# A change to a kernel

A Trainium2 kernel in Tile. Each change is traced through the code before it is run; then its result is given, and at the end why.

## The inputs

From the reference program:

~~~python
D_MODEL = 1024
BATCH = 1
SEQ = 256
DEPTH = 2
RMS_EPS = 1e-6
ROPE_THETA = 500000.0
SSD_HEAD_DIM = 64
SSD_D_INNER = D_MODEL
SSD_HEADS = SSD_D_INNER // SSD_HEAD_DIM
SSD_GROUPS = 4
SSD_D_STATE = 128
SSD_CONV = 4
SSD_CHUNK = 256
SSD_CONV_DIM = SSD_D_INNER + 2 * SSD_GROUPS * SSD_D_STATE
DIL_PAIRS = ((128, 1), (512, 4), (2048, 16))
DIL_HEAD_DIM = 64
DIL_HEADS_PER_GROUP = 8
DIL_HEADS = DIL_HEADS_PER_GROUP * len(DIL_PAIRS)
DIL_QKV = DIL_HEADS * DIL_HEAD_DIM
DIL_OUT = DIL_HEADS_PER_GROUP * DIL_HEAD_DIM
MOBA_HEAD_DIM = 64
MOBA_WIDTH = D_MODEL
MOBA_HEADS = MOBA_WIDTH // MOBA_HEAD_DIM
MOBA_BLOCK = 256
MOBA_TOPK = 3
MOBA_Q_CHUNK = 16
EVEN_IN_SIZES = (SSD_D_INNER, SSD_CONV_DIM, SSD_HEADS, DIL_QKV, DIL_QKV, DIL_QKV, DIL_OUT)
EVEN_IN = sum(EVEN_IN_SIZES)
EVEN_MIX = SSD_D_INNER + DIL_OUT
ODD_IN = 4 * MOBA_WIDTH
N_EVEN = (DEPTH + 1) // 2
N_ODD = DEPTH // 2
kernel_name = "hybrid_ssd_dilated_moba_trunk"
~~~

The reference program's inputs, by name, type and shape:

~~~text
x: float32 [1, 256, 1024]
even_norm_w: float32 [1, 1024]
even_w_in: float32 [1, 1024, 8208]
even_conv_w: float32 [1, 2048, 4]
even_conv_b: float32 [1, 2048]
even_dt_bias: float32 [1, 16]
even_a_log: float32 [1, 16]
even_d_skip: float32 [1, 16]
even_ssd_norm_w: float32 [1, 1024]
even_q_norm: float32 [1, 64]
even_k_norm: float32 [1, 64]
even_w_out: float32 [1, 1536, 1024]
odd_norm_w: float32 [1, 1024]
odd_w_in: float32 [1, 1024, 4096]
odd_q_norm: float32 [1, 64]
odd_k_norm: float32 [1, 64]
odd_w_out: float32 [1, 1024, 1024]
~~~

## The kernel

This version passes the check below. Parts that the changes do not touch are left out, as marked.

~~~python
import heapq
from collections import deque
from contextlib import ExitStack, contextmanager
import numpy as np
import concourse.bass as bass
import concourse.tile as tile
from concourse import mybir
from concourse._compat import with_exitstack
F32 = mybir.dt.float32
F32R = mybir.dt.float32r
AF = mybir.ActivationFunctionType
ALU = mybir.AluOpType
AX = mybir.AxisListType
PSUM = bass.MemoryType.PSUM
DRAM = bass.MemoryType.DRAM
D = 1024
S = 256
P = 128
NT = 2
KD = D // P
EPS = 1e-6
NSH = 16
NEV = 8208
Z0, XS0, B0, C0, DT0, Q0, K0, V0, G0 = 0, 1024, 2048, 2560, 3072, 3088, 4624, 6160, 7696
M_G0, M_G1, M_G2, M_CB, TRI, IDN, ROPE = 0, 384, 512, 640, 1024, 1280, 1408
NCONST = ROPE + 4 * 32
R_SSD, R_CB, R_QK, R_CW, R_DTB = 0, 8, 24, 28, 92
NROWS = 93
NWARM = 11
FIRST = 3
NK2, NP384, NRAW, NW, AHEAD = 15, 18, 3, 3, 2
ORDER0 = "q2 v0 k01_0 B C xs1 xs0 z1 dt q01_0 z0 v1 k2 k01_1 v2 q01_1 g".split()
ORDER1 = "q0 k0 v0 g0 q1 k1 v1 g1".split()
PARTS0, PARTS1 = ((0, 8), (8, 4)), ((0, 4), (4, 4))
def weight_tiles():
    def tok(w, cols, k0=0, nk=KD):
        return [(w, k0 + h, 4, 512, cols) for h in range(0, nk, 4)]
    def fm(w, c, n=512):
        return [(w, 0, 8, 256, [(c + h, 256)]) for h in range(0, n, 256)]
    i0, i1, o0, o1 = "even_w_in", "odd_w_in", "even_w_out", "odd_w_out"
    out = lambda w, parts: [t for k0, n in parts for c in range(2) for t in tok(w, [(512 * c, 512)], k0, n)]
    l0 = {"B": fm(i0, B0), "C": fm(i0, C0), "g": fm(i0, G0), "dt": []}
    for h in range(2):
        l0[f"xs{h}"], l0[f"z{h}"] = fm(i0, XS0 + 512 * h), fm(i0, Z0 + 512 * h)
    for n, b in (("q", Q0), ("k", K0)):
        l0[f"{n}2"] = tok(i0, [(b + 1024, 512)])
        for h in range(2):
            l0[f"{n}01_{h}"] = tok(i0, [(b + 256 * h, 256), (b + 512 + 256 * h, 256)])
    for g in range(3):
        l0[f"v{g}"] = tok(i0, [(V0 + 512 * g, 512)])
    l1 = {f"{n}{c}": tok(i1, [(1024 * j + 512 * c, 512)]) for j, n in enumerate("qkv") for c in range(2)}
    l1 |= {f"g{c}": fm(i1, 3072 + 512 * c) for c in range(2)}
    return ([t for n in ORDER0 for t in l0[n]] + out(o0, PARTS0) + [t for n in ORDER1 for t in l1[n]] + out(o1, PARTS1))
def laid_out(arrays):
    out = np.empty((len(weight_tiles()), P, 2048), np.float32)
    for i, (name, k0, nk, _, cols) in enumerate(weight_tiles()):
        w = np.asarray(arrays[name])[0, P * k0:P * (k0 + nk)]
        w = np.concatenate([w[:, c:c + n] for c, n in cols], axis=1)
        out[i] = w.reshape(nk, P, -1).transpose(1, 0, 2).reshape(P, 2048)
    return out
class View:
    def __init__(self, tile_, ap):
        self.tile, self.ap = tile_, ap
    def _on(self, ap):
        return View(self.tile, ap)
    @property
    def shape(self):
        return self.ap.shape
    def __getitem__(self, key):
        return self._on(self.ap[key])
    def rearrange(self, s, **k):
        return self._on(self.ap.rearrange(s, **k))
    def bitcast(self, dt):
        return self._on(self.ap.bitcast(dt))
    def unsqueeze(self, a):
        return self._on(self.ap.unsqueeze(a))
    def to_broadcast(self, shape):
        return self._on(self.ap.to_broadcast(shape))
    def pattern(self, offset, ap):
        return self._on(bass.AP(self.ap.tensor, self.ap.offset + offset, ap))
    def region(self):
        t = self.tile
        if t.whole:
            return slice(0, 1), np.zeros(1, np.int64)
        (pitch, np_), free = self.ap.ap[0], self.ap.ap[1:]
        p0, e0 = divmod(self.ap.offset, t.pitch)
        idx = np.array([e0])
        for st, n in free:
            if st:
                idx = (idx[:, None] + st * np.arange(n)[None, :]).ravel()
        return slice(p0 // 32, (p0 + np_ - 1) // 32 + 1), idx
    def place(self):
        ap = self.ap
        if self.tile.tag.name == "scratch":
            return ap
        return bass.AP(self.tile.buffer(ap.dtype), ap.offset, ap.ap)
class LogicalTile:
    def __init__(self, tag, whole):
        self.tag, self.whole = tag, whole
        self.pitch = tag.pitch
        n = 1 if whole else self.pitch
        self.last = np.full((1 if whole else 4, n), -1, np.int64)
        self.readers = []
        self.seq = len(tag.tiles)
        tag.tiles.append(self)
        self.users = 0
        self.end = 0.0
        self.slot = None
    def buffer(self, dt):
        return self.tag.buffer(self.slot, dt)
class Tag:
    def __init__(self, name, bufs):
        self.name, self.bufs, self.tiles = name, bufs, []
        self.next = 0
        self.free = [(0.0, i) for i in range(len(bufs))]
        self.views = {}
        self.pitch = bufs[0].shape[-1] if len(bufs[0].shape) == 2 else None
    def buffer(self, i, dt):
        if (i, dt) not in self.views:
            b = self.bufs[i]
            self.views[i, dt] = (b if b.dtype == dt else b.bitcast(dt)).tensor
        return self.views[i, dt]
class Op:
    __slots__ = ("engine", "method", "args", "kw", "preds", "succs", "tiles", "cost", "done", "prio", "left",
                 "ready", "start", "end", "seq", "lanes", "shape", "group")
class Recorder:
    def __init__(self, plan, name):
        self._plan, self._name = plan, name
    def __getattr__(self, method):
        return lambda *args, **kw: self._plan.record(self._name, method, args, kw)
def free_size(ap):
    n = 1
    for d in ap.shape[1:]:
        n *= d
    return n
class Plan:
    ENGINES = ("pe", "act", "dve", "pool", "sp")
    DMA_RATE = 330.0
    DMA_LATENCY = 2500.0
    LATENCY = {"pe": 110.0, "act": 60.0, "dve": 60.0, "pool": 110.0, "sp": 80.0}
    GAP = 12.0
    SWITCH = 150.0
    HOLD = 0.0
    def __init__(self, nc, sbuf, psum):
        self.nc, self.sbuf, self.psum = nc, sbuf, psum
        self.ops, self.tags, self.groups = [], {}, []
        self.delay, self.earliest = 0, 0.0
        for e in self.ENGINES:
            setattr(self, e, Recorder(self, e))
    def tag(self, name, bufs, n, dt, space):
        if name not in self.tags:
            pool = {"sb": self.sbuf, "ps": self.psum}[space]
            self.tags[name] = Tag(name, [pool.tile([128, n], dt, name=f"{name}_{i}") for i in range(bufs)])
        return self.tags[name]
    def tile(self, shape, name, bufs=1, n=None, dt=F32, space="sb"):
        size = 1
        for d in shape[1:]:
            size *= d
        tag = self.tag(name, bufs, n or size, dt, space)
        t = LogicalTile(tag, space == "ps")
        v = View(t, tag.bufs[0][:shape[0], :size])
        if len(shape) == 3:
            v = v.rearrange("p (a b) -> p a b", a=shape[1])
        elif len(shape) == 4:
            v = v.rearrange("p (a b c) -> p a b c", a=shape[1], b=shape[2])
        return v
    def scratch(self, ap):
        tag = Tag("scratch", [ap])
        return View(LogicalTile(tag, True), ap)
    @contextmanager
    def group(self):
        first = len(self.ops)
        yield
        self.groups.append([op.seq for op in self.ops[first:] if op.engine == "pe"])
    @contextmanager
    def later(self, n):
        self.delay += n
        yield
        self.delay -= n
    @contextmanager
    def not_before(self, ns):
        self.earliest = ns
        yield
        self.earliest = 0.0
    def record(self, engine, method, args, kw):
        op = Op()
        op.engine, op.method, op.args, op.kw = engine, method, args, kw
# ... lines 188 to 190 left out
        op.group = None
        outs = [args[0]] + ([kw["accum_out"]] if kw.get("accum_out") is not None else [])
        if method == "tensor_tensor_reduce":
            outs.append(args[7])
        ins = [a for a in list(args[1:]) + [v for k, v in kw.items() if k != "accum_out"]
               if isinstance(a, View) and not any(a is o for o in outs)]
        preds, tiles = set(), []
        for v in ins:
            self.touch(op, v, False, preds, tiles)
        for v in outs:
            if isinstance(v, View):
                self.touch(op, v, True, preds, tiles)
        preds.discard(-1)
        preds.discard(op.seq)
        op.preds, op.tiles, op.succs = preds, tiles, []
        for t in tiles:
            t.users += 1
        op.cost, op.done = self.price(op, outs, ins)
        self.ops.append(op)
    def touch(self, op, v, write, preds, tiles):
        t = v.tile
# ... lines 212 to 218 left out
        mask = np.zeros(t.last.shape, bool)
        mask[q, idx] = True
# ... lines 221 to 253 left out
        views = list(ins) + list(outs)
# ... lines 255 to 302 left out
        todo, now, order = len(ops), 0.0, []
# ... lines 304 to 410 left out
        for tag, tiles in need.items():
# ... lines 412 to 420 left out
    def take(self, tiles):
        for t in sorted({t for t in tiles if t.slot is None}, key=lambda t: t.seq):
            if t.tag.name == "scratch":
                continue
            f = min(t.tag.free)
            t.tag.free.remove(f)
            t.slot = f[1]
    def emit(self, tc):
        order = self.order()
        eng = {"pe": self.nc.tensor, "act": self.nc.scalar, "dve": self.nc.vector, "pool": self.nc.gpsimd,
               "sp": self.nc.sync}
        real = lambda a: a.place() if isinstance(a, View) else a
        with tc.manual_schedule():
            for op in order:
                getattr(eng[op.engine], op.method)(*[real(a) for a in op.args],
                                                   **{k: real(v) for k, v in op.kw.items()})
def host_constants():
    c = np.zeros((P, NCONST), np.float32)
    p = np.arange(P)[:, None]
    j = np.arange(S)[None, :]
    def blocks(valid):
        lo = valid(p, j[:, :P])
        hi = valid(p + P, j)
        return np.concatenate([lo, hi], axis=1)
# ... lines 445 to 469 left out
def trunk_kernel(ctx: ExitStack, tc: tile.TileContext, x, tiles_host, dtw_host, norms, xt_host, params, bparams, consts, causal_mask, out):
    nc = tc.nc
    pool = ctx.enter_context(tc.tile_pool(name="sb", bufs=1))
    dram = ctx.enter_context(tc.tile_pool(name="dr", bufs=1, space=DRAM))
    psum = ctx.enter_context(tc.tile_pool(name="ps", bufs=1, space=PSUM))
    plan = Plan(nc, pool, psum)
    pe, act, dve, gps, sp = plan.pe, plan.act, plan.dve, plan.pool, plan.sp
    count = [0]
    def sb(shape, dt=F32, tag=None, bufs=1, name=None):
        count[0] += 1
        return plan.tile(shape, tag or f"{name}_{count[0]}", bufs, dt=dt)
    def k2():
        return sb([P, 512], tag="k2", bufs=NK2)
    def p384():
        return sb([P, 384], tag="p", bufs=NP384)
    def pst(tag, shape=(P, 512)):
        tag, bufs = ("acc", 3) if tag == "acc" else ("x", 5)
        return plan.tile(shape, tag, bufs, n=512, space="ps")
    heads8 = lambda v: v.rearrange("p (h e) -> p h e", h=8)
    two = lambda v: v.rearrange("p (f s) -> p f s", f=2)
# ... lines 490 to 493 left out
        _, _, nk, n, _ = specs[i]
# ... lines 495 to 498 left out
        for size in pieces:
# ... lines 500 to 507 left out
        for size in pieces:
# ... lines 509 to 513 left out
    def weights():
        i = wpos[0]
        wpos[0] += 1
        while len(wq) < min(i + AHEAD + 1, len(specs)):
            load_split()
        return wq[i]
# ... lines 520 to 528 left out
    def load_x(t):
        for h in range(2):
            xt[t, h] = k2()
            sp.dma_start(xt[t, h], xv[:, t, 512 * h:512 * h + 512])
    def rstd_pow(dst, src, scale, eps=None):
        gps.tensor_scalar(dst, src, scale, EPS if eps is None else eps, ALU.mult, ALU.add)
        gps.tensor_tensor(dst, dst, nhalf[:, :src.shape[-1]], ALU.pow)
    class Rows:
        def __init__(self, of):
            self.of, self.r, self.eps = of, [None] * NT, [None] * NT
    ncol = sb([P, 2 * KD], name="ncol")
    all1 = sb([P, P], name="all1")
    def rms(t, rows):
        ssq = sb([P, 2], tag="ssqx", bufs=2)
        for h in range(2):
            act.activation(k2(), xt[t, h], AF.Square, accum_out=ssq[:, h:h + 1])
        r = sb([P, 3], tag="rx", bufs=4)
        dve.tensor_tensor(r[:, 0:1], ssq[:, 0:1], ssq[:, 1:2], ALU.add)
        rstd_pow(r[:, 1:2], r[:, 0:1], 1.0 / D)
        dve.tensor_scalar(r[:, 2:3], r[:, 0:1], EPS / D, EPS * EPS, ALU.mult, ALU.add)
        rows.r[t], rows.eps[t] = r[:, 1:2], r[:, 2:3]
    def along_tokens(cols):
        n = len(cols)
        d = sb([P, 512], tag="k2", bufs=NK2)
        for i, c in enumerate(cols):
            dve.tensor_scalar(d[:, P * i:P * i + P], ident, c, None, ALU.mult)
        rp = pst("s")
        pe.matmul(rp[:, :P * n], all1, d[:, :P * n], start=True, stop=True)
        return rp
    def split_scaled(hi, lo, src, col):
        act.activation(hi, src, AF.Copy, scale=col)
        dve.scalar_tensor_tensor(lo, src, col, hi.bitcast(F32), ALU.mult, ALU.subtract)
    def enter(t, h, layer):
        tp = pst("t", (P, 4, P))
        for i in range(4):
            pe.transpose(tp[:, i, :], xt[t, h][:, P * i:P * i + P], ident)
        for i in range(4):
            k, ts_ = 4 * h + i, slice(P * t, P * t + P)
            split_scaled(xh[:, k, ts_], xl[:, k, ts_], tp[:, i, :], ncol[:, KD * layer + k:KD * layer + k + 1])
    def mm3(acc, a, b, first, last):
        pe.matmul(acc, a[0], b[0], start=first, stop=False)
        pe.matmul(acc, a[0], b[1], start=False, stop=False)
        pe.matmul(acc, a[1], b[0], start=False, stop=last)
    blocks = lambda v: v.rearrange("p (i b) -> p b i", b=2)
    def proj_tok(rows_of, t_first=False, perm=False):
        accs = [pst("acc") for _ in range(NT)]
        w = {}
# ... lines 576 to 589 left out
    def proj_fm():
        acc = pst("acc", (P, 2, S))
        wh, wl = weights()
        for f in range(2):
            fs = slice(P * f, P * f + P)
            for k in range(KD):
                first, last = k == 0, k == KD - 1
                pe.matmul(acc[:, f, :], wh[:, k, fs], xh[:, k, :], start=first, stop=False)
                pe.matmul(acc[:, f, :], wh[:, k, fs], xl[:, k, :], start=False, stop=False)
                pe.matmul(acc[:, f, :], wl[:, k, fs], xh[:, k, :], start=False, stop=last)
        return acc
    def silu_fm(scale=None):
        acc = proj_fm()
        if scale is not None:
            a = two(k2())
            dve.tensor_tensor(a, acc, scale.unsqueeze(1).to_broadcast([P, 2, S]), ALU.mult)
            acc = a
        th = two(k2())
        act.activation(th, acc, AF.Tanh, scale=0.5)
        g = two(k2())
        dve.scalar_tensor_tensor(g, th, 1.0, acc, ALU.add, ALU.mult)
        return g
    def split(src):
        hi, lo = (sb([P, S], F32R, tag="mix", bufs=24) for _ in range(2))
        act.copy(hi, src)
        dve.tensor_tensor(lo, src, hi.bitcast(F32), ALU.subtract)
        return hi, lo
    def out_proj(mix, parts, finish, by_column=(), halves=False):
        accs, half_accs, nk = {}, [], len(mix)
        for k0, n in parts:
            w = {}
            last = k0 + n == nk
            def run(t, c, k, cols=slice(0, 512)):
                h, l = mix[k]
                ts_ = slice(P * t, P * t + P)
                wh, wl = w[c, (k - k0) // 4]
                kk = (k - k0) % 4
                mm3(accs[t, c], (h[:, ts_], l[:, ts_]), (wh[:, kk, cols], wl[:, kk, cols]), k == 0, k == nk - 1)
            def run_halves(k, hf):
                accs[NT - 1, 1] = half_accs[hf]
                run(NT - 1, 1, k, slice(256 * hf, 256 * hf + 256))
            if not last:
                for c in range(2):
                    for i in range(n // 4):
                        w[c, i] = weights()
                        for t in range(NT):
                            split_up = halves and (t, c) == (NT - 1, 1)
                            if k0 + i == 0:
                                if split_up:
                                    half_accs += [pst("o", (P, 256)) for _ in range(2)]
                                else:
                                    accs[t, c] = pst("o" if (t, c) == (1, 1) else "acc")
                            for k in range(k0 + 4 * i, k0 + 4 * i + 4):
                                if split_up:
# ... lines 644 to 647 left out
            else:
# ... lines 649 to 657 left out
                for hf in range(2 if halves else 0):
                    for k in range(k0, nk):
                        run_halves(k, hf)
                    finish(NT - 1, 1, half_accs[hf], hf)
    state, done, posts = {}, set(), []
    def settle():
        for item in list(posts):
            name, deps, fn = item
            if item in posts and deps <= done:
                posts.remove(item)
                fn()
                done.add(name)
                settle()
    def run_steps(steps, order, after=lambda i: None):
        for i, n in enumerate(order):
            fn = steps[n]
            fn()
            done.add(n)
            after(i)
            settle()
        assert not posts
# ... lines 679 to 682 left out
    nw4 = sb([P, 8], name="nw4")
    dcol = sb([P, 8], name="dcol")
    rope = []
    cmask = cst[:, M_G0:M_G0 + 384]
    ones = cst[:, TRI + P:TRI + P + 1]
    tri = cst[:, TRI:TRI + P]
    full1 = cst[:, TRI + P:TRI + 2 * P]
    def small_params():
        rows = sb([NROWS, P], name="rows")
        sp.dma_start(rows, params)
        sp.dma_start(cst[:, ROPE:], consts[:, ROPE:])
        sp.dma_start(bp, bass.AP(bparams.tensor, bparams.offset, [[0, P], [1, 160]]))
        tp = pst("t")
        pe.transpose(tp[:, :NROWS], rows, ident[:NROWS, :NROWS])
        dve.tensor_copy(pc, tp[:, :NROWS])
# ... lines 698 to 703 left out
        dv = bp[:, 16:32].rearrange("p (b h) -> p b h", h=2)
        dve.tensor_copy(dcol[0:64, :], dv[0:64, :, 0])
        dve.tensor_copy(dcol[64:128, :], dv[64:128, :, 1])
        for i in range(4):
            tab = sb([P, 2, NT, 16], name=f"rope{i}")
            for j in range(2):
                c0 = ROPE + 64 * (i % 2) + 32 * j
                src = cst[:, c0:c0 + 32].rearrange("p (t c) -> p t c", t=NT)
                wsl = bp[:, 32 + 32 * i + 16 * j:48 + 32 * i + 16 * j]
                gps.tensor_tensor(tab[:, j], src, wsl.unsqueeze(1).to_broadcast([P, NT, 16]), ALU.mult)
            rope.append(tab)
    def dt_path():
        with plan.not_before(24000.0):
            sp.dma_start(flat(dtw), dtw_host)
        act.copy(dthl[:, :, 0:16], dtw)
        dve.tensor_tensor(dthl[:, :, 16:32], dtw, dthl[:, :, 0:16].bitcast(F32), ALU.subtract)
        negA = sb([P, 16], name="negA")
        act.activation(negA, bp[:, 0:16], AF.Exp)
        acc = pst("o")
        for k in range(KD):
            pe.matmul(acc[:32, :S], dthl[:, k, :], xh[:, k, :], start=k == 0, stop=False)
            pe.matmul(acc[:32, :S], dthl[:, k, :], xl[:, k, :], start=False, stop=k == KD - 1)
        dtf = sb([32, S], name="dtf")
        act.activation(dtf, acc[:32, :S], AF.Identity, bias=pc[0:32, R_DTB:R_DTB + 1])
        tp = pst("o", (P, NT, 256))
        for t in range(NT):
            pe.transpose(tp[:, t, 0:32], dtf[:, P * t:P * t + P], ident[:32, :32])
        u, au, e, s, s2, q = (sb([P, 32], name=n) for n in ("u", "au", "e", "sr", "s2", "qq"))
        ut = u.rearrange("p (t h) -> p t h", t=NT)
        dve.tensor_copy(ut, tp[:, :, 0:16])
        dve.tensor_tensor(ut, ut, tp[:, :, 16:32], ALU.add)
        dve.scalar_tensor_tensor(au, u, -1.0, u, ALU.mult, ALU.max)
        act.activation(e, au, AF.Exp, scale=-1.0)
        dve.tensor_scalar(s, e, 2.0, None, ALU.add)
        dve.reciprocal(s, s)
        dve.tensor_tensor(s, s, e, ALU.mult)
        dve.tensor_tensor(s2, s, s, ALU.mult)
        dve.tensor_scalar(q, s2, 1.0 / 17, None, ALU.mult)
        for c in (15, 13, 11, 9, 7, 5, 3):
            dve.scalar_tensor_tensor(q, q, 1.0 / c, s2, ALU.add, ALU.mult)
        dve.scalar_tensor_tensor(q, q, 1.0, s, ALU.add, ALU.mult)
        dve.tensor_scalar(u, u, 0.0, None, ALU.max)
        dt = sb([P, NT, 16], name="dt")
        dve.scalar_tensor_tensor(flat(dt), q, 2.0, u, ALU.mult, ALU.add)
        a = sb([P, NT, 16], name="a")
        dve.scalar_tensor_tensor(a, dt, -1.0, negA.unsqueeze(1).to_broadcast([P, NT, 16]), ALU.mult, ALU.mult)
        cp = pst("o")
        pe.matmul(cp[:, 0:16], tri, a[:, 0, :], start=True, stop=True)
        pe.matmul(cp[:, 16:32], full1, a[:, 0, :], start=True, stop=False)
        pe.matmul(cp[:, 16:32], tri, a[:, 1, :], start=False, stop=True)
        cs = sb([P, NT, 16], name="cs")
        ncs = sb([P, NT, 16], name="ncs")
        dve.tensor_copy(flat(cs), cp[:, :32])
        dve.tensor_scalar(ncs, cs, -1.0, None, ALU.mult)
        tp = pst("o")
        for t in range(NT):
            pe.transpose(tp[:16, P * t:P * t + P], cs[:, t, :], ident)
        csr = sb([16, S], name="csr")
        dve.tensor_copy(csr, tp[:16, :S])
        cd = plan.scratch(dram.tile([16, S], F32, name="cd", tag="cd"))
        sp.dma_start(cd, csr)
        state.update(dt=dt, ncs=ncs, cd=cd)
    def conv_block(i):
        acc = proj_fm()
        xc = two(k2())
        for f in range(2):
            b = 2 * i + f
            w = lambda k: pc[:, R_CW + 16 * k + b:R_CW + 16 * k + b + 1]
            act.activation(xc[:, f, :], acc[:, f, :], AF.Identity, bias=pc[:, R_CB + b:R_CB + b + 1], scale=w(3))
            for k in (2, 1, 0):
                d = 3 - k
                dve.scalar_tensor_tensor(xc[:, f, d:], acc[:, f, :S - d], w(k), xc[:, f, d:], ALU.mult, ALU.add)
        th = two(k2())
        outs = [p384() for _ in range(2)]
        act.activation(th, xc, AF.Tanh, scale=0.5)
        for f in range(2):
            dve.scalar_tensor_tensor(outs[f][:, :S], th[:, f, :], 1.0, xc[:, f, :], ALU.add, ALU.mult)
        return outs
    def conv_step(name, i):
        def fn():
            state[name] = conv_block(i) + conv_block(i + 1)
        return fn
    def cb():
        cbm = []
        for g in range(4):
            Bg, Cg = state["B"][g], state["C"][g]
            cp = pst("s")
            pe.matmul(cp[:, 0:256], Bg[:, 0:P], Cg[:, 0:S], start=True, stop=True)
            pe.matmul(cp[:, 256:384], Bg[:, P:S], Cg[:, P:S], start=True, stop=True)
            m = p384()
            dve.tensor_tensor(m, cp[:, :384], cst[:, M_CB:M_CB + 384], ALU.mult)
            cbm.append(m)
        state["cbm"] = cbm
    def xs_tok(hf):
        def fn():
            xs, dt = state[f"xs{hf}"], state["dt"]
            out = []
            for t in range(NT):
                tp = pst("t")
                for b in range(4):
                    pe.transpose(tp[:, P * b:P * b + P], xs[b][:, P * t:P * t + P], ident)
                xd = heads8(k2())
                dve.tensor_tensor(xd, heads8(tp), dt[:, t, 8 * hf:8 * hf + 8].unsqueeze(2).to_broadcast([P, 8, 64]),
                                  ALU.mult)
                out.append(xd)
            state[f"xdt{hf}"] = out
        return fn
    def z_step(hf):
        def fn():
            state[f"z{hf}"] = [silu_fm() for _ in range(2)]
        return fn
    def ssd(hf):
        def fn():
            xs, xdt, gates, ncs, cd = (state[n] for n in (f"xs{hf}", f"xdt{hf}", f"z{hf}", "ncs", "cd"))
            ysq = sb([P, NT, 2], name=f"ysq{hf}")
            sqs, ys = [], []
            for bb in range(4):
                b, gg = 4 * hf + bb, bb // 2
                g = 2 * hf + gg
                if bb % 2 == 0:
                    csb = sb([P, 4, S], tag="qkT", bufs=4)
                    sp.dma_start(csb, cd.pattern(4 * g * S, [[0, P], [S, 4], [1, S]]))
                ms = []
                for h in (2 * b, 2 * b + 1):
                    m = p384()
                    for sl, st in ((slice(0, 256), 0), (slice(256, 384), 1)):
                        dve.tensor_scalar(m[:, sl], csb[:, h % 4, P * st:], ncs[:, st, h:h + 1], 0.0, ALU.add, ALU.min)
                    act.activation(m, m, AF.Exp)
                    dve.tensor_tensor(m, m, state["cbm"][g], ALU.mult)
                    ms.append(m)
                yp = pst("s")
                with plan.group():
                  for st, (c0, n, l0) in enumerate(((0, 256, 0), (256, 128, 128))):
                    for j in range(2):
                        pe.matmul(yp[64 * j:64 * j + 64, l0:l0 + n], xdt[st][:, 2 * bb + j, :], ms[j][:, c0:c0 + n],
                                  start=st == 0, stop=st == 1)
                y = xs[bb][:, :S]
                dve.scalar_tensor_tensor(y, y, dcol[:, b:b + 1], yp[:, :S], ALU.mult, ALU.add)
                dve.tensor_tensor(y, y, gates[bb // 2][:, bb % 2, :], ALU.mult)
                sq = p384()[:, :S]
                act.activation(sq, y, AF.Square)
                sqs.append(sq)
                ys.append(y)
                if bb % 2:
                    dve.tensor_tensor(sq, sqs[bb - 1], sq, ALU.add)
                    qp = pst("o")
                    for t in range(NT):
                        pe.matmul(qp[:, t:t + 1], sq[:, P * t:P * t + P], ones, start=True, stop=True)
                    dve.tensor_copy(ysq[:, :, gg], qp[:, 0:2])
            rstd_pow(flat(ysq), flat(ysq), 1.0 / (256 * 16))
            ybc = two(along_tokens([ysq[:, t, gg:gg + 1] for gg in range(2) for t in range(NT)]))
            for bb in range(4):
                b = 4 * hf + bb
                y = ys[bb]
                dve.scalar_tensor_tensor(y, y, nw4[:, b:b + 1], ybc[:, bb // 2, :], ALU.mult, ALU.mult)
                state["mix", b] = split(y)
        return fn
    def qk_chunk(kind, rows, t_first=False, norm=slice(0, 0)):
        accs = proj_tok(rows, t_first)
        T = sb([P, 4, S], tag="qkT", bufs=4)
        tab, rs = rope[kind], []
        for t in range(NT):
            acc = accs[t]
            raw = heads8(k2())
            act.copy(flat(raw), acc)
            sq = heads8(k2())
            act.activation(flat(sq), acc, AF.Square)
            r = sb([P, 8], tag="rq", bufs=12)
            dve.tensor_reduce(r, sq, AX.X, ALU.add)
            rstd_pow(r, r, 1.0 / 64, rows.eps[t])
            rs.append(r)
            h = slice(0, 8) if kind % 2 else norm
            n = h.stop - h.start
            if n:
                dve.tensor_tensor(raw[:, h, :], raw[:, h, :], r[:, h].unsqueeze(2).to_broadcast([P, n, 64]), ALU.mult)
            t1 = sb([P, 8, 16], tag="t1", bufs=2)
            t2 = sb([P, 8, 16], tag="t2", bufs=2)
            dve.tensor_tensor(t1, raw[:, :, 0:16], tab[:, 0, t, :].unsqueeze(1).to_broadcast([P, 8, 16]), ALU.mult)
            pitch = raw.ap.ap[0][0]
            swapped = raw.pattern(8, [[pitch, P], [64, 8], [-8, 2], [1, 8]])
            dve.tensor_tensor(t2.rearrange("p h (i e) -> p h i e", i=2), swapped,
                              tab[:, 1, t, :].rearrange("p (i e) -> p i e", i=2).unsqueeze(1).to_broadcast([P, 8, 2, 8]),
                              ALU.mult)
            dve.tensor_tensor(raw[:, :, 0:16], t1, t2, ALU.add)
            tp = pst("t", (P, 4, P))
            for i in range(4):
                pe.transpose(tp[:, i, :], flat(raw)[:, P * i:P * i + P], ident)
            act.activation(T[:, :, P * t:P * t + P], tp, AF.Copy, scale=qkcol[:, kind:kind + 1])
        return T, rs
    TILES = ((0, slice(0, 128)), (1, slice(128, 384)))
    BLOCKS = ((0, slice(0, 128)), (1, slice(128, 256)))
    def scores(q, k, j, mask, stats, dilated=False):
        (qT, qr), (kT, _) = q, k
        sps, pts = [pst("s") for _ in range(2)], [p384() for _ in range(2)]
        parts = BLOCKS if dilated else TILES
        with plan.group():
            for t, sl in parts:
                for i in range(2):
                    a, b = (v[64 * i:64 * i + 64, j // 2, :] for v in (qT, kT))
                    if dilated:
                        pe.matmul(sps[i][:, sl], blocks(a)[:, t], blocks(b)[:, t], start=True, stop=True)
                    else:
                        pe.matmul(sps[i][:, sl], a[:, P * t:P * t + P], b[:, 0:P * t + P], start=True, stop=True)
        for i in range(2):
            for t, sl in parts:
                mn, den = stats[i][t]
                dve.tensor_tensor_reduce(pts[i][:, sl], sps[i][:, sl], mask[:, 0:128] if dilated else mask[:, sl],
                                         1.0 if dilated else qr[t][:, j + i:j + i + 1], 3e38, ALU.add, ALU.min, mn)
                act.activation(pts[i][:, sl], pts[i][:, sl], AF.Exp, bias=mn, scale=-1.0, accum_out=den)
        return pts
    def p_transposed(pt, c, dilated=False):
        n = 2 if dilated else 3
        for t, sl in BLOCKS if dilated else TILES:
            dve.tensor_scalar(pt[:, sl], pt[:, sl], c[t], 0.5, ALU.mult, ALU.mult)
        tp = pst("t")
        for i in range(n):
            pe.transpose(tp[:, P * i:P * i + P], pt[:, P * i:P * i + P], ident)
        pT = p384()
        act.copy(pT[:, :P * n], tp[:, :P * n])
        return pT
    def pv(op, pTs, vs, first, last, dilated=False):
        for kt, (c0, n, l0) in enumerate(((0, 128, 0), (128, 128, 0)) if dilated else ((0, 256, 0), (256, 128, 128))):
            for j in range(2):
                o = op[64 * j:64 * j + 64, :]
                o = blocks(o)[:, kt] if dilated else o[:, l0:l0 + n]
                pe.matmul(o, vs[j][kt], pTs[j][:, c0:c0 + n], start=first and kt == 0, stop=last and kt == 1)
    def v_chunk(rows, perm=False):
        accs = proj_tok(rows, perm=perm)
        vt = []
        for t in range(NT):
            v = heads8(k2())
            if rows.r[t] is None:
                act.copy(flat(v), accs[t])
            else:
                act.activation(flat(v), accs[t], AF.Copy, scale=rows.r[t])
            vt.append(v)
        return vt
    def gate_out(op, g2):
        o = p384()[:, :S]
        dve.tensor_tensor(o, op, g2, ALU.mult)
        return split(o)
    masks = {0: cst[:, M_G0:M_G0 + 384]}
    masks[1], masks[2] = (cst[:, m:m + 128] for m in (M_G1, M_G2))
    pts, s0, sd, coef = {}, {}, {}, {}
    for hf in range(2):
        s0[hf] = sb([P, NT, 8], name=f"s0{hf}")
        sd[hf] = [sb([P, 2, 8], name=f"s{g}{hf}") for g in (1, 2)]
    def slot_scores(g, pr, q, k, j):
        hf, c = pr // 2, 2 * (pr % 2)
        st = s0[hf] if g == 0 else sd[hf][g - 1]
        views = [[(st[:, t, c + i:c + i + 1], st[:, t, 4 + c + i:5 + c + i]) for t in range(2)] for i in range(2)]
        pts[g, pr] = scores(q, k, j, masks[g], views, g > 0)
    def merge(hf):
        def fn():
            tok = plan.scratch(dram.tile([S, 8], F32, name=f"tok{hf}", tag=f"tok{hf}"))
            blk = plan.scratch(dram.tile([S, 8], F32, name=f"blk{hf}", tag=f"blk{hf}"))
            mine = sb([P, 2, 8], name=f"mine{hf}")
            theirs = {"tok": sb([P, NT, 8], name=f"in_tok{hf}"), "blk": sb([P, 2, 8], name=f"in_blk{hf}")}
            sp.dma_start(tok.pattern(0, [[8, P], [8 * P, NT], [1, 8]]), s0[hf])
            sp.dma_start(theirs["blk"], tok.pattern(0, [[16, P], [8, 2], [1, 8]]))
            a, b = sd[hf]
            dve.tensor_tensor(mine[:, :, 0:4], a[:, :, 0:4], b[:, :, 0:4], ALU.min)
            e = [sb([P, 2, 4], name=f"e{g}{hf}") for g in range(2)]
            t = sb([P, 2, 4], name=f"t{hf}")
            for g in range(2):
                dve.tensor_tensor(e[g], mine[:, :, 0:4], sd[hf][g][:, :, 0:4], ALU.subtract)
                act.activation(e[g], e[g], AF.Exp)
            dve.tensor_tensor(mine[:, :, 4:8], e[0], a[:, :, 4:8], ALU.mult)
            dve.tensor_tensor(t, e[1], b[:, :, 4:8], ALU.mult)
            dve.tensor_tensor(mine[:, :, 4:8], mine[:, :, 4:8], t, ALU.add)
            sp.dma_start(blk.pattern(0, [[16, P], [8, 2], [1, 8]]), mine)
            sp.dma_start(theirs["tok"], blk.pattern(0, [[8, P], [8 * P, NT], [1, 8]]))
            for side, own in (("tok", s0[hf]), ("blk", mine)):
                ot = theirs[side]
                m, eo, et, z = (sb([P, 2, 4], name=f"{n}{side}{hf}") for n in ("m", "eo", "et", "z"))
                dve.tensor_tensor(m, own[:, :, 0:4], ot[:, :, 0:4], ALU.min)
                for x_, y_ in ((eo, own), (et, ot)):
                    dve.tensor_tensor(x_, m, y_[:, :, 0:4], ALU.subtract)
                    act.activation(x_, x_, AF.Exp)
                dve.tensor_tensor(z, eo, own[:, :, 4:8], ALU.mult)
                dve.tensor_tensor(et, et, ot[:, :, 4:8], ALU.mult)
                dve.tensor_tensor(z, z, et, ALU.add)
                dve.reciprocal(z, z)
                dve.tensor_tensor(eo, eo, z, ALU.mult)
                if side == "tok":
                    coef[0, hf] = eo
                else:
                    for g in range(2):
                        dve.tensor_tensor(e[g], e[g], eo, ALU.mult)
                        coef[g + 1, hf] = e[g]
        return fn
    def dil_pair(pr):
        def fn():
            op = pst("o")
            todo = []
            for g in range(3):
                cf, c = coef[g, pr // 2], 2 * (pr % 2)
                pTs = [p_transposed(pts[g, pr][j], [cf[:, t, c + j:c + j + 1] for t in range(2)], g > 0)
                       for j in range(2)]
                vs = [[state[f"v{g}"][t][:, 2 * pr + j, :] for t in range(NT)] for j in range(2)]
                todo.append((pTs, vs, g == 0, g == 2, g > 0))
            with plan.group():
                for args in todo:
                    pv(op[:, :S], *args)
            o = p384()[:, :S]
            act.copy(o, op[:, :S])
            state["o", pr] = o
        return fn
    def dil_gate(pr):
        def fn():
            o = state["o", pr]
            dve.tensor_tensor(o, o, state["g"][pr // 2][:, pr % 2, :], ALU.mult)
            state["mix", 8 + pr] = split(o)
        return fn
    def qk_step(name, kind, **kw):
        def fn():
            state[name] = qk_chunk(kind, now["x"], **kw)
        return fn
    def v_step(name, perm=False):
        def fn():
            state[name] = v_chunk(now["x"], perm)
        return fn
    def g_step(name):
        def fn():
            state[name] = [silu_fm(now["scale"]) for _ in range(2)]
        return fn
    def scores01(s):
        def fn():
            for pr in range(2):
                for g in range(2):
                    slot_scores(g, 2 * s + pr, state[f"q01_{s}"], state[f"k01_{s}"], 4 * g + 2 * pr)
        return fn
    def scores2(s):
        def fn():
            for pr in (2 * s, 2 * s + 1):
                slot_scores(2, pr, state["q2"], state["k2"], 2 * pr)
        return fn
    steps0 = {
        "B": conv_step("B", 4),
        "C": conv_step("C", 6),
        "xs0": conv_step("xs0", 0),
        "xs1": conv_step("xs1", 2),
        "z0": z_step(0),
        "z1": z_step(1),
        "q01_0": qk_step("q01_0", 0, norm=slice(4, 8)),
        "k01_0": qk_step("k01_0", 1),
        "q01_1": qk_step("q01_1", 0, norm=slice(4, 8)),
        "k01_1": qk_step("k01_1", 1),
        "q2": qk_step("q2", 0, norm=slice(0, 8)),
        "k2": qk_step("k2", 1),
        "v0": v_step("v0"),
        "v1": v_step("v1", True),
        "v2": v_step("v2", True),
        "g": g_step("g"),
        "dt": dt_path,
    }
    steps1 = {}
    for c in range(2):
# ... lines 1062 to 1064 left out
        steps1[f"g{c}"] = g_step(f"G{c}")
    warm = k2()
    dve.memset(warm, 0.0)
    wp = pst("o")
    for _ in range(NWARM):
        pe.matmul(wp[:, 0:128], warm[:, 0:128], warm[:, 0:128], start=True, stop=True)
    dve.memset(all1, 1.0)
    act.activation(k2()[:, :8], nhalf, AF.Copy, scale=1.0)
    sp.dma_start(ncol, norms)
    xf = [two(k2()) for _ in range(4)]
    entry = [tuple(sb([P, S], F32R, tag="mix", bufs=24) for _ in range(2)) for _ in range(KD)]
    def load_xf(j):
        sp.dma_start(flat(xf[j]), xt_host[j])
        for f in range(2):
            k = 2 * j + f
            split_scaled(*entry[k], xf[j][:, f, :], ncol[:, k:k + 1])
# ... lines 1081 to 1083 left out
    load_split([lambda: load_xf(3)])
    sp.dma_start(ident, consts[:, IDN:IDN + P])
    first, normal = Rows(lambda k: entry[k]), Rows(lambda k: (xh[:, k, :], xl[:, k, :]))
    with plan.later(60):
# ... lines 1088 to 1093 left out
    with plan.later(120):
        for t in range(NT):
            rms(t, first)
    now = {"x": first, "scale": None}
    def normalise():
        rp = along_tokens(first.r)
        for j in range(4):
            for f in range(2):
                k = 2 * j + f
                dve.scalar_tensor_tensor(xf[j][:, f, :], xf[j][:, f, :], ncol[:, k:k + 1], rp[:, :S], ALU.mult, ALU.mult)
            hs = xh[:, 2 * j:2 * j + 2, :]
            act.copy(hs, xf[j])
            dve.tensor_tensor(xl[:, 2 * j:2 * j + 2, :], xf[j], hs.bitcast(F32), ALU.subtract)
    def switch(n):
        if n == FIRST - 2:
            normalise()
            with plan.not_before(21000.0):
                sp.dma_start(cst[:, :IDN], consts[:, :IDN])
        if n == FIRST - 1:
            now["x"] = normal
    both = lambda n: {f"{n}0", f"{n}1"}
    posts += [
# ... lines 1116 to 1120 left out
        ("s01_0", {"q01_0", "k01_0"}, scores01(0)),
        ("s2_0", {"q2", "k2"}, scores2(0)),
        ("m0", {"s01_0", "s2_0"}, merge(0)),
        ("pair0", {"m0", "v0", "v1", "v2"}, dil_pair(0)),
# ... lines 1125 to 1130 left out
    ] + [(f"gate{i}", {f"pair{i}", "g"}, dil_gate(i)) for i in range(4)
    ]
    run_steps(steps0, ORDER0, switch)
    for t in range(NT):
        load_x(t)
    later = Rows(lambda k: (xh[:, k, :], xl[:, k, :]))
    def add_x(t, c, acc):
        dve.tensor_tensor(xt[t, c], xt[t, c], acc, ALU.add)
        enter(t, c, 1)
        if c == 1:
            rms(t, later)
    out_proj([state["mix", k] for k in range(12)], PARTS0, add_x, (0, 1))
    rp = along_tokens(later.r)
    scale = k2()[:, :S]
    act.copy(scale, rp[:, :S])
    now.update(x=later, scale=scale)
    done.clear()
    pts1 = {}
    sp.dma_start(cmask, causal_mask)
    def scores1(c):
        def fn():
            for j in range(0, 8, 2):
                st = sb([P, 3, 2, 2], tag="st", bufs=8)
                pt = scores(state[f"Q{c}"], state[f"K{c}"], j, cmask, [[(st[:, 0, i, t:t + 1], st[:, 1, i, t:t + 1]) for t in range(NT)] for i in range(2)])
                dve.reciprocal(st[:, 2], st[:, 1])
                pts1[8 * c + j] = (pt, st)
        return fn
    def pairs1(c):
        def fn():
            for j in range(0, 8, 2):
                pt, st = pts1[8 * c + j]
                pTs = [p_transposed(pt[i], [st[:, 2, i, t:t + 1] for t in range(NT)]) for i in range(2)]
                op = pst("o")
                with plan.group():
                  pv(op[:, :S], pTs, [[state[f"V{c}"][t][:, j + i, :] for t in range(NT)] for i in range(2)], True, True)
                state["mix1", 4 * c + j // 2] = gate_out(op[:, :S], state[f"G{c}"][j // 4][:, (j // 2) % 2, :])
        return fn
    for c in range(2):
        posts += [(f"s{c}", {f"q{c}", f"k{c}"}, scores1(c)), (f"pairs{c}", {f"s{c}", f"v{c}", f"g{c}"}, pairs1(c))]
    run_steps(steps1, ORDER1)
    ov = out[0].rearrange("(t p) d -> p t d", p=P)
    def store(t, c, acc, half=None):
        for h in range(2) if half is None else (half,):
            sl = slice(256 * h, 256 * h + 256)
            dve.tensor_tensor(xt[t, c][:, sl], xt[t, c][:, sl], acc[:, sl] if half is None else acc, ALU.add)
            sp.dma_start(ov[:, t, 512 * c + 256 * h:512 * c + 256 * h + 256], xt[t, c][:, sl])
    out_proj([state["mix1", k] for k in range(8)], PARTS1, store, (1,), True)
    plan.emit(tc)
_WEIGHTS = ['even_w_in', 'even_w_out', 'odd_w_in', 'odd_w_out']
def kernel(**inputs):
    import concourse.bacc as _bacc
    from concourse.bass_utils import run_bass_kernel_spmd as _run
    nc = _bacc.Bacc("TRN2", target_bir_lowering=False, num_devices=1)
    given = {"x": np.ascontiguousarray(inputs["x"]), "tiles": laid_out(inputs)}
    dtw = np.asarray(inputs["even_w_in"])[0, :, DT0:DT0 + 16]
# ... lines 1186 to 1201 left out
    for name, a in given.items():
        arrays[f"in_{name}_dram"] = a
        args.append(nc.dram_tensor(f"in_{name}_dram", a.shape, mybir.dt.from_np(a.dtype), kind="ExternalInput").ap())
    args.append(nc.dram_tensor("out_0_dram", (1, S, D), F32, kind="ExternalOutput").ap())
# ... lines 1206 to 1210 left out
~~~

## The check

Each version is built for the chip and then run in the instruction-level simulator with its race detector on. The run must end, and the outputs must be finite and agree with the reference within bounds. A version can fail by a data race, a semaphore race, a deadlock, NaN or inf, wrong values, a read of memory that it has not written, or a refusal by the build. The simulator fills memory that was never written with NaN and refuses most reads of bytes that still belong to an earlier tile. Tile gives a tile its slot at its first write; tiles of one tag take their slots in the order in which the code first writes them, while other ready work may be reordered; a deadlock over slots is found when the kernel is built. The race detector takes semaphore waits and drains, with what follows from them, as order. Queue order serves between TensorE's matmuls and transposes, except in the row-tile case below; on another engine it does not order a compute instruction's write after an earlier compute instruction's read, whatever the distance. It also counts as data races, when nothing orders them, two engines on one PSUM bank and 32-partition quadrant, reads included; two matmuls from different row tiles of one tiling mode into one bank and quadrant; and two Pool instructions in which different Q7 cores both read or both write the same 16 partitions, the cores being counted from each operand's start partition. A wait on an engine's compute instruction covers its earlier compute instructions. Most reads of SBUF or PSUM bytes last written under another tensor's name are refused, padding included.

## Change 1, to the kernel above

~~~diff
--- before.py
+++ after.py
@@ -28,6 +28,7 @@
 NROWS = 93
 NWARM = 11
 FIRST = 3
+PAIRS = 2
 NK2, NP384, NRAW, NW, AHEAD = 15, 18, 3, 3, 2
 ORDER0 = "q2 v0 k01_0 B C xs1 xs0 z1 dt q01_0 z0 v1 k2 k01_1 v2 q01_1 g".split()
 ORDER1 = "q0 k0 v0 g0 q1 k1 v1 g1".split()
@@ -817,39 +818,40 @@
             xs, xdt, gates, ncs, cd = (state[n] for n in (f"xs{hf}", f"xdt{hf}", f"z{hf}", "ncs", "cd"))
             ysq = sb([P, NT, 2], name=f"ysq{hf}")
             sqs, ys = [], []
-            for bb in range(4):
-                b, gg = 4 * hf + bb, bb // 2
+            for gg in range(2):
                 g = 2 * hf + gg
-                if bb % 2 == 0:
-                    csb = sb([P, 4, S], tag="qkT", bufs=4)
-                    sp.dma_start(csb, cd.pattern(4 * g * S, [[0, P], [S, 4], [1, S]]))
+                csb = sb([P, 4, S], tag="qkT", bufs=4)
+                sp.dma_start(csb, cd.pattern(4 * g * S, [[0, P], [S, 4], [1, S]]))
                 ms = []
-                for h in (2 * b, 2 * b + 1):
+                for h in range(4 * g, 4 * g + 4):
                     m = p384()
                     for sl, st in ((slice(0, 256), 0), (slice(256, 384), 1)):
                         dve.tensor_scalar(m[:, sl], csb[:, h % 4, P * st:], ncs[:, st, h:h + 1], 0.0, ALU.add, ALU.min)
                     act.activation(m, m, AF.Exp)
                     dve.tensor_tensor(m, m, state["cbm"][g], ALU.mult)
                     ms.append(m)
-                yp = pst("s")
+                yp = two(pst("s"))
                 with plan.group():
-                  for st, (c0, n, l0) in enumerate(((0, 256, 0), (256, 128, 128))):
-                    for j in range(2):
-                        pe.matmul(yp[64 * j:64 * j + 64, l0:l0 + n], xdt[st][:, 2 * bb + j, :], ms[j][:, c0:c0 + n],
-                                  start=st == 0, stop=st == 1)
-                y = xs[bb][:, :S]
-                dve.scalar_tensor_tensor(y, y, dcol[:, b:b + 1], yp[:, :S], ALU.mult, ALU.add)
-                dve.tensor_tensor(y, y, gates[bb // 2][:, bb % 2, :], ALU.mult)
-                sq = p384()[:, :S]
-                act.activation(sq, y, AF.Square)
-                sqs.append(sq)
-                ys.append(y)
-                if bb % 2:
-                    dve.tensor_tensor(sq, sqs[bb - 1], sq, ALU.add)
-                    qp = pst("o")
-                    for t in range(NT):
-                        pe.matmul(qp[:, t:t + 1], sq[:, P * t:P * t + P], ones, start=True, stop=True)
-                    dve.tensor_copy(ysq[:, :, gg], qp[:, 0:2])
+                    for i in range(2):
+                        for st, (c0, n, l0) in enumerate(((0, 256, 0), (256, 128, 128))):
+                            for j in range(2):
+                                pe.matmul(yp[64 * j:64 * j + 64, i, l0:l0 + n], xdt[st][:, 4 * gg + 2 * i + j, :],
+                                          ms[2 * i + j][:, c0:c0 + n], start=st == 0, stop=st == 1)
+                for i in range(2):
+                    bb = 2 * gg + i
+                    b = 4 * hf + bb
+                    y = xs[bb][:, :S]
+                    dve.scalar_tensor_tensor(y, y, dcol[:, b:b + 1], yp[:, i, :], ALU.mult, ALU.add)
+                    dve.tensor_tensor(y, y, gates[bb // 2][:, bb % 2, :], ALU.mult)
+                    sq = p384()[:, :S]
+                    act.activation(sq, y, AF.Square)
+                    sqs.append(sq)
+                    ys.append(y)
+                dve.tensor_tensor(sq, sqs[bb - 1], sq, ALU.add)
+                qp = pst("o")
+                for t in range(NT):
+                    pe.matmul(qp[:, t:t + 1], sq[:, P * t:P * t + P], ones, start=True, stop=True)
+                dve.tensor_copy(ysq[:, :, gg], qp[:, 0:2])
             rstd_pow(flat(ysq), flat(ysq), 1.0 / (256 * 16))
             ybc = two(along_tokens([ysq[:, t, gg:gg + 1] for gg in range(2) for t in range(NT)]))
             for bb in range(4):
@@ -892,25 +894,32 @@
         return T, rs
     TILES = ((0, slice(0, 128)), (1, slice(128, 384)))
     BLOCKS = ((0, slice(0, 128)), (1, slice(128, 256)))
-    def scores(q, k, j, mask, stats, dilated=False):
-        (qT, qr), (kT, _) = q, k
-        sps, pts = [pst("s") for _ in range(2)], [p384() for _ in range(2)]
-        parts = BLOCKS if dilated else TILES
+    def scores(todo):
+        banks, room = [], 0
+        for *_, dilated in todo:
+            size = 256 if dilated else 384
+            if room < size:
+                pair, room = [pst("s") for _ in range(2)], 512
+            banks.append([v[:, 512 - room:512 - room + size] for v in pair])
+            room -= size
+        out = [[p384() for _ in range(2)] for _ in todo]
         with plan.group():
-            for t, sl in parts:
-                for i in range(2):
-                    a, b = (v[64 * i:64 * i + 64, j // 2, :] for v in (qT, kT))
-                    if dilated:
-                        pe.matmul(sps[i][:, sl], blocks(a)[:, t], blocks(b)[:, t], start=True, stop=True)
-                    else:
-                        pe.matmul(sps[i][:, sl], a[:, P * t:P * t + P], b[:, 0:P * t + P], start=True, stop=True)
-        for i in range(2):
-            for t, sl in parts:
-                mn, den = stats[i][t]
-                dve.tensor_tensor_reduce(pts[i][:, sl], sps[i][:, sl], mask[:, 0:128] if dilated else mask[:, sl],
-                                         1.0 if dilated else qr[t][:, j + i:j + i + 1], 3e38, ALU.add, ALU.min, mn)
-                act.activation(pts[i][:, sl], pts[i][:, sl], AF.Exp, bias=mn, scale=-1.0, accum_out=den)
-        return pts
+            for ((qT, _), (kT, _), j, _, _, dilated), sps in zip(todo, banks):
+                for t, sl in BLOCKS if dilated else TILES:
+                    for i in range(2):
+                        a, b = (v[64 * i:64 * i + 64, j // 2, :] for v in (qT, kT))
+                        if dilated:
+                            pe.matmul(sps[i][:, sl], blocks(a)[:, t], blocks(b)[:, t], start=True, stop=True)
+                        else:
+                            pe.matmul(sps[i][:, sl], a[:, P * t:P * t + P], b[:, 0:P * t + P], start=True, stop=True)
+        for ((_, qr), _, j, mask, stats, dilated), sps, pts in zip(todo, banks, out):
+            for i in range(2):
+                for t, sl in BLOCKS if dilated else TILES:
+                    mn, den = stats[i][t]
+                    dve.tensor_tensor_reduce(pts[i][:, sl], sps[i][:, sl], mask[:, 0:128] if dilated else mask[:, sl],
+                                             1.0 if dilated else qr[t][:, j + i:j + i + 1], 3e38, ALU.add, ALU.min, mn)
+                    act.activation(pts[i][:, sl], pts[i][:, sl], AF.Exp, bias=mn, scale=-1.0, accum_out=den)
+        return out
     def p_transposed(pt, c, dilated=False):
         n = 2 if dilated else 3
         for t, sl in BLOCKS if dilated else TILES:
@@ -952,7 +961,7 @@
         hf, c = pr // 2, 2 * (pr % 2)
         st = s0[hf] if g == 0 else sd[hf][g - 1]
         views = [[(st[:, t, c + i:c + i + 1], st[:, t, 4 + c + i:5 + c + i]) for t in range(2)] for i in range(2)]
-        pts[g, pr] = scores(q, k, j, masks[g], views, g > 0)
+        return q, k, j, masks[g], views, g > 0
     def merge(hf):
         def fn():
             tok = plan.scratch(dram.tile([S, 8], F32, name=f"tok{hf}", tag=f"tok{hf}"))
@@ -1029,14 +1038,16 @@
         return fn
     def scores01(s):
         def fn():
-            for pr in range(2):
-                for g in range(2):
-                    slot_scores(g, 2 * s + pr, state[f"q01_{s}"], state[f"k01_{s}"], 4 * g + 2 * pr)
+            for g in (1, 0):
+                prs = (2 * s, 2 * s + 1)
+                got = scores([slot_scores(g, 2 * s + pr, state[f"q01_{s}"], state[f"k01_{s}"], 4 * g + 2 * pr) for pr in range(2)])
+                pts[g, prs[0]], pts[g, prs[1]] = got
         return fn
     def scores2(s):
         def fn():
-            for pr in (2 * s, 2 * s + 1):
-                slot_scores(2, pr, state["q2"], state["k2"], 2 * pr)
+            prs = (2 * s, 2 * s + 1)
+            for pr, pt in zip(prs, scores([slot_scores(2, pr, state["q2"], state["k2"], 2 * pr) for pr in prs])):
+                pts[2, pr] = pt
         return fn
     steps0 = {
         "B": conv_step("B", 4),
@@ -1149,11 +1160,16 @@
     sp.dma_start(cmask, causal_mask)
     def scores1(c):
         def fn():
-            for j in range(0, 8, 2):
-                st = sb([P, 3, 2, 2], tag="st", bufs=8)
-                pt = scores(state[f"Q{c}"], state[f"K{c}"], j, cmask, [[(st[:, 0, i, t:t + 1], st[:, 1, i, t:t + 1]) for t in range(NT)] for i in range(2)])
-                dve.reciprocal(st[:, 2], st[:, 1])
-                pts1[8 * c + j] = (pt, st)
+            for j0 in range(0, 8, 2 * PAIRS):
+                todo, sts = [], []
+                for j in range(j0, j0 + 2 * PAIRS, 2):
+                    st = sb([P, 3, 2, 2], tag="st", bufs=8)
+                    views = [[(st[:, 0, i, t:t + 1], st[:, 1, i, t:t + 1]) for t in range(NT)] for i in range(2)]
+                    todo.append((state[f"Q{c}"], state[f"K{c}"], j, cmask, views, False))
+                    sts.append(st)
+                for (_, _, j, *_), st, pt in zip(todo, sts, scores(todo)):
+                    dve.reciprocal(st[:, 2], st[:, 1])
+                    pts1[8 * c + j] = (pt, st)
         return fn
     def pairs1(c):
         def fn():
~~~

### Trace

1. Hunks in order.
 - Constants: adds `PAIRS = 2`.
 - `ssd`: loops over `gg` instead of `bb`. Tag "p" holds four `m` tiles at once instead of two, and one "x" bank `yp = two(pst("s"))` serves two head blocks. Tag "qkT" still gives one `csb` per `gg`.
 - `scores`: takes a list `todo`. It packs regions of 256 or 384 columns into pairs of "x" banks, allocates all `p384` results first, and puts all matmuls in one group.
 - `slot_scores`: returns a tuple and stores nothing.
 - `scores01`, `scores2`: call `scores` with two items and store `pts[g, pr]`. `g` now runs 1, then 0.
 - `scores1`: two pairs per call, with the "st" tiles made two at a time.
 - No explicit semaphore is touched.

2. Indices in `ssd`. The old heads were `2*b, 2*b+1` with b = 4hf+bb. The new ones are `range(4 * g, 4 * g + 4)` with g = 2hf+gg.
 - hf=0, gg=0: old bb=0,1 gives heads 0..3; new gives 0..3.
 - hf=0, gg=1: new gives 4..7; old bb=2,3 gives 4..7.
 - hf=1, gg=1: g=3, heads 12..15; old b=6,7 gives the same.

 The weights index `4 * gg + 2 * i + j` equals the old `2 * bb + j` with bb = 2gg+i. `ms[2 * i + j]` holds head 4g+2i+j, so stationary and moving operands match. `csb[:, h % 4, P * st:]` reads 256 and 128 columns, the widths of the two `m` slices.

3. Can packing two accumulations in one bank lose a partial sum? `start=st == 0` clears bits over the whole 2 KiB bank for the quadrants written, as the Trainium skill's PSUM page states.
 - i=0: st=0, j=0 starts on partitions 0-63, columns 0:256. st=0, j=1 starts on partitions 64-127, other quadrants. Then st=1 adds to columns 128:256, where the bits are set.
 - i=1: its starts clear bits of columns 0:255, but i=0 has received its last add by then. Data stays. The st=1 writes land in columns 384:512, whose bits the i=1 start set.

 The two groups are never open together in one quadrant, provided PE keeps this order. The bank is one region in `LogicalTile` (`whole` is true for "ps"), and matmuls are issued under `plan.group()`. The dependence edges come from `touch`, and the deciding lines there are left out; a single `last` entry per bank can only chain these writes. No partial sum is lost.

4. Is every byte of `yp[:, i, :]` written before DVE reads it? For each i, st=0 writes 256 columns on both 64-partition halves. That is all 128 partitions by 256 columns, twice, which fills 512 columns. The operand shapes are [128, 256] for y and `yp[:, i, :]`, with a single PSUM tensor input. VectorE permits that.

5. The tail after the inner loop. On leaving `for i in range(2)`, bb = 2gg+1 and `sq` is the second square. For gg=0, `sqs[0]` is added; for gg=1, bb=3 and `sqs[2]` is added. That is the old pairing. `ysq[:, :, gg]` then gets each group once, and `ys[bb]` has entries 0..3.

6. Packing in `scores`, by trips.
 - Dilated: item 0 has room 0 < 256, so a new pair, room 512, slice 0:256, room 256. Item 1 finds 256 < 256 false, same pair, slice 256:512, room 0.
 - Non-dilated: item 0 takes slice 0:384, leaving room 128. Item 1 has 128 < 384, so a second pair, slice 0:384.

 No slice leaves its 512-column bank, and a 256-column matmul at 128:384 stays in it. `BLOCKS` slices inside the 256-column view address 0:128 and 128:256.

7. Do different row tiles meet in one bank? Operands start at partition `64 * i`, so i=0 and i=1 are different row tiles. Destination `sps[i]` comes from `pair[i]`: bank pair[0] sees only i=0 and pair[1] only i=1, for both packed items. A bank shared by items 0 and 1 is therefore written by one row tile. Each matmul has start and stop both true, so a later clear costs nothing. Across reuse of a bank, the DVE reads lie between the old writes and the new.

8. Can DVE read item 0 while PE writes item 1 in the same bank? All matmuls are recorded before the first `tensor_tensor_reduce`, and the bank is one region. The read therefore depends on the last writer, item 1's matmul. The other new engine pair, PE against DVE on `yp`, is covered by the same rule: both i blocks are written first.

9. "x" slots: 5. A non-dilated call needs 4 banks in one group. Program order leaves no other "x" tile live there: `qk_chunk` ends its "t" banks with the `act.activation` into T, and layer 0's `out_proj` is finished before `scores1`. So 4 of 5 are used. Could layer 1's `half_accs` take two first, leaving three? `take` sorts by `seq`. Those halves are created after `scores1(1)`, so they are unlikely to precede it. The slot test `fits` and `order` are partly left out.

10. "p" slots: 18. This is the tight count.
 - After B and C, `cb` peaks at 8 + 4 = 12 and then 4 `cbm` remain. xs1 and xs0 add 8, giving 12.
 - After dt, with z1 ready, `ssd(1)` adds four `m`: 16. It ends with cbm 0,1 and xs0: 6.
 - q01_0 completes `scores01(0)`: 2 g × 2 pairs × 2 = 8, giving 14.
 - z0 then allows `ssd(0)`: 14 + 4 `m` = 18. Old was 16.

 18 of 18 fits. The group frees the four `m` before `sq` is taken. gg=1: cbm 1, xs0 4, pts 8, m 4 = 17.

11. Can this full tag deadlock through reordering or grouping? Take the earliest unexecuted operation. Lower tiles of its tag are already placed, and if no higher ones are placed before it, the tiles held are those live in program order, at most 18. The `m` tiles are created and filled one by one by DVE before the PE group, and the group takes no further "p" tile. The exact post list is partly hidden; the dependences of `ssd` follow from the states it reads. No cycle follows from the printed lines.

12. Creation order against first write. `out` is built as item 0 i=0, i=1, item 1 i=0, i=1, and the reduce loop first writes it in that order. Banks: pair 0 then pair 1, i=0 before i=1, matching the matmul loop. "st": 2 tiles per call, 4 per c, 8 in total with `bufs=8`. The first reduce writes item 0's st before item 1's. "qkT" takes one `csb` per gg as before.

13. Consumers. `pts[1, 0]`, `pts[1, 1]`, then `pts[0, 0]`, `pts[0, 1]` are stored before the post "s01_0" is marked done. `merge` needs `s01_0` and `s2_0`, so all of `s0`, `sd` is written. `scores2` passes `2 * pr` with global pr, as before. `dve.reciprocal(st[:, 2], st[:, 1])` now follows both items' `accum_out` writes, which fill all four entries. The name `pts` inside `scores` is a local loop target; the outer dictionary is untouched. `out` is likewise local.

14. Weighing. Arithmetic is unchanged; banks are legal by row tile and by clear region. The riskiest new access is the packed `yp`, where i=1's start clears i=0's bits; it is closed by the loop `for i in range(2)` standing outside `st`, which finishes i=0 first. The remaining risk is the "p" tag at exactly 18 under a planner whose lines are hidden, a possible deadlock but not a shown one. Forecast: the version is expected to pass.

Verdict before the run: it passes the check (chance of passing: 87 in 100).

### Result

The version passed the check. It also gave the right result on a Trainium2 chip.

## Why change 1 passed

A near version failed with a data race:

~~~text
PsumBankConflict: PSUM bank conflict (core 0): PE WRITE(x_0_97) and the earlier PE WRITE(x_0_97) both use PSUM bank 0, partitions 0-31, and nothing orders them: the earlier instruction is PE instruction #893 and engine PE is only synchronized with PE instructions through #872. PSUM collision: two Tensor Engine matmuls from different row tiles (stationary operands at SBUF partitions 0 and 64, tiling mode 64x128) write the same PSUM bank quadrant (partitions 0-127 and 0-127) without ordering. The PE array runs different row tiles of one tiling mode concurrently; on trn2 this is NRT error 1004 (PSUM_COLLISION) at 4 or more fp32 columns per matmul and silently wrong sums at 1-2 columns.
[cut]
~~~

From that version to this one:

~~~diff
--- before.py
+++ after.py
@@ -896,11 +896,11 @@
     BLOCKS = ((0, slice(0, 128)), (1, slice(128, 256)))
     def scores(todo):
-        banks = []
+        banks, room = [], 0
         for *_, dilated in todo:
-            if dilated:
-                bank = pst("s")
-                banks.append([bank[:, S * i:S * i + S] for i in range(2)])
-            else:
-                banks.append([pst("s") for _ in range(2)])
+            size = 256 if dilated else 384
+            if room < size:
+                pair, room = [pst("s") for _ in range(2)], 512
+            banks.append([v[:, 512 - room:512 - room + size] for v in pair])
+            room -= size
         out = [[p384() for _ in range(2)] for _ in todo]
         with plan.group():
@@ -1039,7 +1039,8 @@
     def scores01(s):
         def fn():
-            for pr in range(2):
-                got = scores([slot_scores(g, 2 * s + pr, state[f"q01_{s}"], state[f"k01_{s}"], 4 * g + 2 * pr) for g in range(2)])
-                pts[0, 2 * s + pr], pts[1, 2 * s + pr] = got
+            for g in (1, 0):
+                prs = (2 * s, 2 * s + 1)
+                got = scores([slot_scores(g, 2 * s + pr, state[f"q01_{s}"], state[f"k01_{s}"], 4 * g + 2 * pr) for pr in range(2)])
+                pts[g, prs[0]], pts[g, prs[1]] = got
         return fn
     def scores2(s):
~~~

The easiest place to break was the packing of several score matmuls into one PSUM bank. For i = 0 and i = 1 the operands start at SBUF partitions 0 and 64 (`v[64 * i:64 * i + 64, j // 2, :]`), so they use different row tiles.

The passing code takes `pair, room = [pst("s") for _ in range(2)], 512` and appends `[v[:, 512 - room:512 - room + size] for v in pair]`. Bank `pair[0]` therefore receives only i = 0 and `pair[1]` only i = 1. Two dilated items still share a bank, at columns 0:256 and 256:512. They come from one row tile, where TensorE queue order serves.

The near version cut both row tiles out of one bank: `bank[:, S * i:S * i + S] for i in range(2)`. Its message names two PE writes to `x_0_97`, stationary operands at partitions 0 and 64, in tiling mode 64x128 and unordered. The pair is likely the i = 0 and i = 1 matmuls of a dilated item. Disjoint columns do not help.

The message and the Trainium skill's PSUM page state the same rule: different row tiles may not write one bank and quadrant at the same time.

The packed `yp` is safe for another reason. Its matmuls contract over all 128 partitions, and block i = 0 has had its last add before the starts of i = 1 clear the bits.

The trace in hindsight. The forecast was right. Step 7 decided it: "bank pair[0] sees only i=0 and pair[1] only i=1". Step 3 rightly closed the clearing of bits in `yp`.

Step 10 is false in "Old was 16". At the old bb = 1 of `ssd(0)`, with the same 8 score tiles held, the "p" tiles are 8 + 4 of xs0 + 2 `cbm` + 1 earlier `sq` + 2 `m` = 17. The new peak of 18 stands, so the growth is one. Its "`cb` peaks at 8 + 4 = 12" is false too: each `m` is first written after the two matmuls that last read its `Bg` and `Cg`, so two tiles can go before each new one comes, and the count stays at 8 or below. The peak of 18 does not rest on that figure.

Step 14 named `yp` as the riskiest access, while the near run shows the score banks were.

Steps 3, 9 and 11 leaned partly on left-out lines of `touch`, `fits` and `order`. The pass settles the doubt about a deadlock at 18 "p" slots and 5 "x" slots for this build.

To carry over. When matmuls are packed into fewer PSUM banks, list for each bank the start partitions of the operands that write it. If they belong to different row tiles and nothing orders them, disjoint columns do not make it safe.
